# A change to a kernel

A Trainium2 kernel in Tile for eight cores. Each change is traced through the code before it is run; then its result is given, and at the end why.

## The inputs

From the reference program:

~~~python
D_MODEL = 1024
BATCH = 1
SEQ = 512
DEPTH = 2
N_MEM = 256
HEAD_DIM = 128
DN_HEADS = D_MODEL // HEAD_DIM
FOX_HEADS = D_MODEL // HEAD_DIM
MEM_HEADS = 4
MIX_WIDTH = D_MODEL
MEM_WIDTH = MEM_HEADS * HEAD_DIM
D_FF = 4 * D_MODEL
CONV_WIDTH = 4
CHUNK = 64
Q_BLOCK = 128
EPS = 1e-6
N_DN = (DEPTH + 1) // 2
N_FOX = DEPTH // 2
DN_IN = 4 * MIX_WIDTH + 2 * DN_HEADS + MEM_WIDTH
FOX_IN = 4 * MIX_WIDTH + FOX_HEADS + MEM_WIDTH
OUT_IN = MIX_WIDTH + MEM_WIDTH
kernel_name = "hybrid_deltanet_fox_memory_decoder"
_drawn_inputs = setup_float32
def setup_float32(seed: int = 0) -> dict:
    key = jax.random.key(0)
    ks = jax.random.split(key, 20)
    f32 = jnp.float32
    def dense(k, shape, fan_in):
        return jax.random.normal(k, shape, f32) * fan_in ** -0.5
    def gain(k, shape):
        return 1.0 + 0.02 * jax.random.normal(k, shape, f32)
    dt = jnp.exp(jax.random.uniform(ks[9], (N_DN, DN_HEADS), f32, math.log(1e-3), math.log(1e-1)))
    return {
        "x": jax.random.normal(ks[0], (BATCH, SEQ, D_MODEL), f32),
        "mem": jax.random.normal(ks[1], (BATCH, N_MEM, D_MODEL), f32),
        "mem_norm_w": gain(ks[2], (D_MODEL,)),
        "w_mem_kv": dense(ks[3], (D_MODEL, 2 * MEM_WIDTH), D_MODEL),
        "mem_k_norm_w": gain(ks[4], (HEAD_DIM,)),
        "norm1_w": gain(ks[5], (DEPTH, D_MODEL)),
        "dn_w_in": dense(ks[6], (N_DN, D_MODEL, DN_IN), D_MODEL),
        "dn_conv_w": dense(ks[7], (N_DN, CONV_WIDTH, 3 * MIX_WIDTH), CONV_WIDTH),
        "dn_a_log": jnp.log(jax.random.uniform(ks[8], (N_DN, DN_HEADS), f32, 1.0, 16.0)),
        "dn_dt_bias": dt + jnp.log(-jnp.expm1(-dt)),
        "dn_o_norm_w": gain(ks[10], (N_DN, HEAD_DIM)),
        "fox_w_in": dense(ks[11], (N_FOX, D_MODEL, FOX_IN), D_MODEL),
        "fox_f_bias": jax.random.uniform(ks[12], (N_FOX, FOX_HEADS), f32, 1.0, 4.0),
        "fox_q_norm_w": gain(ks[13], (N_FOX, HEAD_DIM)),
        "fox_k_norm_w": gain(ks[14], (N_FOX, HEAD_DIM)),
        "memq_norm_w": gain(ks[15], (DEPTH, HEAD_DIM)),
        "w_out": dense(ks[16], (DEPTH, OUT_IN, D_MODEL), OUT_IN),
        "norm2_w": gain(ks[17], (DEPTH, D_MODEL)),
        "w_mlp1": dense(ks[18], (DEPTH, D_MODEL, D_FF), D_MODEL),
        "w_mlp2": dense(ks[19], (DEPTH, D_FF, D_MODEL), D_FF),
    }
def setup_float32(seed=0):
    import zlib
    import numpy as np
    out = dict(_drawn_inputs(seed))
    spreads = {}
    factors = {'mem_norm_w': 8.0,
     'mem_k_norm_w': 8.0,
     'norm1_w': 3.099,
     'dn_o_norm_w': 5.026,
     'fox_q_norm_w': 8.0,
     'fox_k_norm_w': 8.0,
     'memq_norm_w': 8.0}
    for name, (base, spread) in spreads.items():
        noise = np.random.default_rng([zlib.crc32(name.encode()), seed]).standard_normal(out[name].shape)
        drawn = base * np.exp(spread * noise) if base else spread * noise
        out[name] = __import__('jax').numpy.asarray(drawn.astype(out[name].dtype))
    for name, factor in factors.items():
        out[name] = (out[name] * factor).astype(out[name].dtype)
    return out
def setup_inputs():
    return {k: jnp.asarray(v).astype(jnp.bfloat16) for k, v in setup_float32(0).items()}
~~~

## The kernel

This version passes the check below. Parts that the changes do not touch are left out, as marked.

~~~python
import numpy as np
import ml_dtypes
import concourse.bass as bass
from concourse import mybir
BF = mybir.dt.bfloat16
F32 = mybir.dt.float32
ALU = mybir.AluOpType
ACTF = mybir.ActivationFunctionType
AX = mybir.AxisListType
P = 128
T = 512
TB = 256
NB = T // TB
CB = TB // P
EPS = 1e-6
GROUP = [list(range(8))]
ALL = ("core_a", "core_b", "hbm")
LEVELS = (1, 2, 4, 8, 16, 32, 64)
def input_shard_spec():
    return {
        "w_out": (None, None, ALL),
        "w_mlp1": (None, None, ALL),
        "w_mlp2": (None, ALL, None),
        "norm2_w": (None, ALL),
        "dn_a_log": (None, ALL),
        "dn_dt_bias": (None, ALL),
        "fox_f_bias": (None, ALL),
    }
def _tables():
    idx = np.arange(P)
    eye = np.eye(P, dtype=np.float32)
    upper = (idx[:, None] <= idx[None, :]).astype(np.float32)
    neg = []
    for s in LEVELS:
        bi, bj = idx[:, None] // s, idx[None, :] // s
        neg.append(-((bi % 2 == 1) & (bj == bi - 1)).astype(np.float32))
    return np.concatenate([eye, upper, upper.T] + neg, axis=1).astype(ml_dtypes.bfloat16)
class Planner:
    LAT = 0.13
# ... lines 40 to 50 left out
        self.done = {}
# ... lines 52 to 54 left out
    def is_ap(a):
        return hasattr(a, "tensor") and hasattr(a, "shape")
    @staticmethod
    def span(ap):
        try:
            dims = list(ap.ap)
            row = dims[0][0]
            lo = int(ap.offset) % row if row else int(ap.offset)
            return ap.tensor.name, lo, lo + 1 + sum(st * (n - 1) for st, n in dims[1:])
        except Exception:
            return ap.tensor.name, 0, 1 << 30
    def at(self, ap):
        name, lo, hi = self.span(ap)
        return max([t for (a, b), t in self.ready.get(name, {}).items() if a < hi and lo < b], default=0.0)
    def put(self, ap, t):
        name, lo, hi = self.span(ap)
        self.ready.setdefault(name, {})[lo, hi] = max(t, self.ready.get(name, {}).get((lo, hi), 0.0))
    def engine(self, eng, key):
        plan = self
        class Proxy:
            def __getattr__(self, name):
                f = getattr(eng, name)
                if not callable(f):
                    return f
                def call(*args, **kw):
# ... lines 80 to 95 left out
    def note(self, key, name, args, kw):
        aps = [a for a in args if self.is_ap(a)]
        outs = [kw[k] for k in ("out", "accum_out") if self.is_ap(kw.get(k))]
        if not outs or "out" not in kw:
            if not aps:
                return
            outs.append(aps.pop(0))
        ins_ = aps + [v for k, v in kw.items() if k not in ("out", "accum_out") and self.is_ap(v)]
        out = max(aps + outs, key=lambda a: int(np.prod(a.shape[1:])))
        n = 1
        for d in list(out.shape)[1:]:
# ... lines 107 to 127 left out
        if key == "PE":
            n = int(np.prod(outs[-1].shape[1:])) * (4 if f32 else 1)
            tick = int((start + self.phase) / 3.413)
            full = self.cols.get(tick - 1, 0) >= 3060
            cost = 0.000417 * n * (2 if not full else 1.23 if self.cols.get(tick - 2, 0) >= 3060 else 1)
            self.cols[tick] = self.cols.get(tick, 0) + n
            lat = 0.18
# ... lines 135 to 138 left out
        else:
            cost = 0.15 + n * (0.0033 if name == "tensor_scalar" and f32 else 0.0017)
        end = start + cost
        self.cur = (round(start,2), round(end,2), round(dep,2))
# ... lines 143 to 148 left out
    def free(self):
        self.banks += 1
    def quicker(self, dst, src):
        n = int(np.prod(src.shape[1:]))
        dep = max(self.at(src), self.now)
        v = max(self.clock["V"], dep) + 0.064 + n * (0.00104 if src.dtype == F32 else 0.00056)
        s = max(self.clock["S"], dep) + 0.1 + n * 0.0008
        return "V" if v < s else "S"
    def key(self, s):
        bias, bulk = s["bias"], s["bulk"]
        if callable(bias):
            bias, bulk = bias()
        free = min(self.clock["V"], self.clock["S"]) if s["eng"] == "VS" else self.clock[s["eng"]]
        return max(s["time"], free if bulk else 0.0) + bias, s["i"]
    def run(self, *streams):
        live = [dict(bias=b, gen=g, time=0.0, flag=None, take=False, bulk=False, eng="PE", i=i) for i, (b, g) in enumerate(streams)]
        while live:
            ready = [s for s in live if (s["flag"] is None or s["flag"] in self.done) and (not s["take"] or self.banks > 0)]
            assert ready, [s["flag"] for s in live]
            for s in ready:
                if s["flag"] is not None:
                    s["time"], s["flag"] = max(s["time"], self.done[s["flag"]]), None
            s = min(ready, key=self.key)
# ... lines 172 to 180 left out
            s["time"] = self.end
            s["eng"] = r[1] if r is not None and r[0] == "on" else "PE"
            if r is not None:
                if r[0] == "take":
                    s["take"] = True
# ... lines 186 to 189 left out
                elif r[0] == "at":
                    s["time"] = max(s["time"], r[1])
                elif r[0] in ("bias", "bulk"):
                    s["bias"], s["bulk"] = r[1], r[0] == "bulk"
def kernel(tc, ins, outs):
    nc = tc.nc
    out = outs[0]
    plan = Planner()
    V, S, G = plan.engine(nc.vector, "V"), plan.engine(nc.scalar, "S"), plan.engine(nc.gpsimd, "G")
    PE, SP = plan.engine(nc.tensor, "PE"), plan.engine(nc.sync, "SP")
# ... lines 200 to 205 left out
    with (
        tc.tile_pool(name="const", bufs=1) as const,
        tc.tile_pool(name="wts", bufs=1) as wts,
        tc.tile_pool(name="keep", bufs=1) as keep,
        tc.tile_pool(name="work", bufs=2) as work,
        tc.psum_pool(name="psum", bufs=8) as psum,
    ):
        def ps(shape, dtype=F32):
            return psum.tile(shape, dtype, name="ps", tag="ps")
        SHARED = {
# ... lines 216 to 221 left out
        def wk(shape, dtype, name, bufs=None):
            if name in SHARED:
                tag, bufs = SHARED[name]
                return work.tile(shape, dtype, name=name, tag=tag, bufs=bufs)
            if bufs is None:
                return work.tile(shape, dtype, name=name, tag=name)
            return work.tile(shape, dtype, name=name, tag=name, bufs=bufs)
        def copy(dst, src):
            (V.tensor_copy if plan.quicker(dst, src) == "V" else S.copy)(dst, src)
        def tt(dst, a, b, op, slack=0.3):
            n = int(np.prod(dst.shape[1:]))
            dep = max(plan.at(a), plan.at(b), plan.now)
            v = max(plan.clock["V"], dep) + 0.064 + n * 0.00104
            g = max(plan.clock["G"], dep) + 0.15 + n * 0.0017
            (G if g < v + slack else V).tensor_tensor(dst, a, b, op)
        def chain(o, ops, start=True, stop=True):
            for i, (l, r) in enumerate(ops):
                if i and i % 2 == 0:
                    plan.end = plan.clock["PE"]
                    yield
                mm(o, l, r, start and i == 0, stop and i == len(ops) - 1)
        def mm(o, l, r, start, stop):
            n = o.shape[-1]
            if start and plan.fill and len(o.shape) == 2 and n >= P:
                keep_warm(o, l, r, n)
            return PE.matmul(o, l, r, start=start, stop=stop, skip_group_check=True)
        def keep_warm(o, l, r, n):
            dep = max(plan.at(l), plan.at(r))
            now, plan.now = plan.now, 0.0
            while dep - plan.clock["PE"] > 0.25 + 0.001 * n and plan.cols.get(int((plan.clock["PE"] + plan.phase) / 3.413), 0) < 3300:
                PE.matmul(o, ones1[:], bft[:, 0:n], start=True, stop=True, skip_group_check=True)
            plan.now = now
        ones1 = const.tile([P, P], BF, name="ones1")
# ... lines 255 to 258 left out
        xw = [keep.tile([P, 8, TB], BF, name=f"xw{b}", tag=f"ev2{b}") for b in range(NB)]
        S.preload_act_table_set("natural_log_exp_and_others")
        x2d = ins["x"][0]
        x_tm = wts.tile([P, 4, 1024], BF, name="x_tm", tag="w1_1")
        x_src = x2d.rearrange("(n p) d -> p n d", p=P)
        bft = const.tile([P, 10 * P], BF, name="bft")
        vecA = const.tile([8, P], BF, name="vecA")
        vecM = keep.tile([P, P], BF, name="vecM", tag="mo1_1")
        vecB = const.tile([24, P], BF, name="vecB")
        V.memset(vecB[:], 0.0)
        dn_w = wts.tile([P, 5, 8, P], BF, name="dn_w", tag="w2_1")
        fx_w = wts.tile([P, 8, 5 * P + 1], BF, name="fx_w")
# ... lines 271 to 273 left out
        def load_dn(j, eng):
            eng.dma_start(out=dn_w[:, j], in_=dsrc[:, :, bass.ds(hcol + j * 1024, P)])
        convr = const.tile([4, 3, P], BF, name="convr")
# ... lines 277 to 285 left out
        plan.hw = max(plan.hw, 2.6)
# ... lines 287 to 289 left out
        dn_ab = wts.tile([P, 8, 16], BF, name="dn_ab")
# ... lines 291 to 297 left out
        sc3 = const.tile([P, 3], BF, name="sc3")
# ... lines 299 to 308 left out
        mem_tm = keep.tile([P, 2, 1024], BF, name="mem_tm", tag="part1")
        SP.dma_start(out=mem_tm[:], in_=ins["mem"][0].rearrange("(n p) d -> p n d", p=P))
        t_mem = plan.dma + 0.95
        mw = wts.tile([P, 2, 8, P], BF, name="mw")
# ... lines 313 to 318 left out
        xres = keep.tile([P, 4, P], BF, name="xres")
        SP.dma_start(out=xres[:], in_=x_src[:, :, bass.ds(hcol, P)])
        wo, wom, w1, w2 = [], [], [], []
        def load_layer(l):
            a = wts.tile([P, 8, P], BF, name=f"wo{l}")
            b = wts.tile([P, 4, P], BF, name=f"wom{l}")
            SP.dma_start(out=a[:], in_=ins["w_out"][l, 0:1024, :].rearrange("(k p) c -> p k c", p=P))
            SP.dma_start(out=b[:], in_=ins["w_out"][l, 1024:1536, :].rearrange("(k p) c -> p k c", p=P))
            c = wts.tile([P, 8, 512], BF, name=f"w1_{l}", tag=f"w1_{l}")
            SP.dma_start(out=c[:], in_=ins["w_mlp1"][l].rearrange("(k p) c -> p k c", p=P))
            d = wts.tile([P, 4 + l, 1024], BF, name=f"w2_{l}", tag=f"w2_{l}")
            SP.dma_start(out=d[:, 0:4, :], in_=ins["w_mlp2"][l].rearrange("(k p) c -> p k c", p=P))
            wo.append(a), wom.append(b), w1.append(c), w2.append(d)
        load_layer(0)
        for dst, src in ((0, 0), (1, 1), (2, 3), (3, 2)):
# ... lines 334 to 338 left out
        fpt = const.tile([P, 4, P], F32, name="fpt")
        identF, triF, cmask, cmaskT = (fpt[:, i, :] for i in range(4))
        id4 = const.tile([P, 4, P], BF, name="id4")
        ident4 = id4[:].rearrange("p a i -> p (a i)")
        def tables():
            V.tensor_copy(triF, maskU)
            V.tensor_scalar(cmaskT, maskU, 1.0, 1e30, op0=ALU.subtract, op1=ALU.mult)
            for i in range(4):
                G.tensor_copy(id4[:, i, :], ident)
            G.tensor_scalar(cmask, bft[:, 2 * P : 3 * P], 1.0, 1e30, op0=ALU.subtract, op1=ALU.mult)
        onesm = const.tile([P, P], BF, name="onesm")
        V.memset(onesm[:], 1.0 / 128)
        onef = const.tile([P, P], F32, name="onef")
        V.memset(onef[:], 1.0)
        onemf = const.tile([P, P], F32, name="onemf")
        V.memset(onemf[:], 1.0 / 128)
        vA = const.tile([P, 28], F32, name="vA")
        vB = const.tile([P, 24], F32, name="vB")
        def col(i, n=1):
            return vA[:, i : i + n] if i < 28 else vB[:, i - 28 : i - 28 + n]
        RS = float(P) ** -0.5
        fq_s = const.tile([P, 3], F32, name="fq_s")
        diag = const.tile([P, 12, P], BF, name="diag")
        def columns_a():
            vps = ps([P, 8], BF)
            PE.transpose(vps[:], vecA[:], ident[0:8, 0:8])
            V.tensor_copy(vA[:, 0:8], vps[:])
        def columns_m():
            vps = ps([P, 8], BF)
            PE.transpose(vps[:], vecM[0:8, :], ident[0:8, 0:8])
            V.tensor_copy(vA[:, 20:28], vps[:])
        def columns_c():
            vps = ps([P, 3, 4], BF)
            for j in range(3):
                PE.transpose(vps[:, j, :], convr[:, j, :], ident[0:4, 0:4])
            V.tensor_copy(vA[:, 8:20], vps[:].rearrange("p j t -> p (j t)"))
        def columns_b():
            vps = ps([P, 24], BF)
            PE.transpose(vps[:], vecB[:], ident[0:24, 0:24])
            V.tensor_copy(vB[:], vps[:])
            V.tensor_scalar(fq_s[:, 0:1], col(FQ), RS, None, op0=ALU.mult)
            V.tensor_scalar(fq_s[:, 1:3], col(MQ, 2), RS, None, op0=ALU.mult)
        def diagonals(j):
            for t in range(4):
                (V if j == 1 else G).tensor_scalar(diag[:, 4 * j + t, :], ident, col(CONV + 4 * j + t), None, op0=ALU.mult)
        eps_t = const.tile([P, 1], F32, name="eps_t")
        V.memset(eps_t[:], EPS)
        eps1 = eps_t[:, 0:1]
        ACT_E = mybir.EngineType.Activation
        def rsqrt(dst, src, bias=None, scale=1.0, power=-0.5):
            if bias is None:
                S.activation(dst, src, ACTF.Ln, scale=scale)
            else:
                S.activation(dst, src, ACTF.Ln, bias=bias, scale=scale)
            S.activation(dst, dst, ACTF.Exp, scale=power)
        def sumsq_bc(src_sq, ones, n=TB):
            o = ps([P, 512])
            mm(o[:, 0:n], ones[:], src_sq, True, True)
            return o
        def gather(name, dst, src, pat, kind):
            n = 1
            for d in list(dst.shape)[1:]:
                n *= d
            t = plan.at(src) + max(1.7, 0.95 + n * mybir.dt.size(dst.dtype) * 3.6e-4)
            plan.put(dst, t)
            with tc.collective(replica_groups=GROUP, shared_outs=[dst], sems=1, stream=name) as cc:
                (recv,) = cc.sems
                inc = cc.remote_dma_broadcast_einops(dst, src, remote_sem=recv, **{kind: pat})
                cc.wait_inc(recv, inc, acquire=[dst])
        def bcast(cols, n, eng=V):
            o = ps([P, n, P])
            for c in range(n):
                g = wk([P, P], F32, "gb", 3)
                eng.tensor_scalar(g[:], onef[:], cols[:, c : c + 1], None, op0=ALU.mult)
                mm(o[:, c, :], g[:], identF, True, True)
            return o
        rs_tm = keep.tile([P, 4], F32, name="rs_tm")
        rs_bc = keep.tile([P, T], F32, name="rs_bc")
        def sumsq_rows(src, dst, eng):
            junk = wk([P, 1024], BF, "junk")
            if eng is S:
                S.activation(junk[:], src, ACTF.Square, accum_out=dst)
            else:
                V.scalar_tensor_tensor(junk[:], src, 1.0, src, op0=ALU.mult, op1=ALU.mult, accum_out=dst)
        def x_transpose(b):
            for kk in range(4):
                tp = ps([P, 2, TB], BF)
                for k in range(2):
                    for c in range(CB):
                        n = CB * b + c
                        PE.transpose(tp[:, k, c * P : (c + 1) * P], x_tm[:, n, (kk * 2 + k) * P : (kk * 2 + k + 1) * P], ident)
                if kk % 2 and (b == 0 or kk > 1):
                    for k in range(2):
                        S.mul(xw[b][:, kk * 2 + k, :], tp[:, k, :], col(N1 + kk * 2 + k))
# ... lines 433 to 435 left out
        ss_x = keep.tile([P, 4], F32, name="ss_x")
        def x_sumsq(b, *which):
            for c in which or range(CB):
                n = CB * b + c
                sumsq_rows(x_tm[:, n, :], ss_x[:, n : n + 1], S)
        def x_rstd(b):
            r = rs_tm[:, b * CB : (b + 1) * CB]
            rsqrt(r, ss_x[:, b * CB : (b + 1) * CB], eps1, 1.0 / 1024)
        def x_bcast(b):
            o = bcast(rs_tm[:, b * CB : (b + 1) * CB], CB)
            V.tensor_copy(rs_bc[:, b * TB : (b + 1) * TB], o[:].rearrange("p c i -> p (c i)"))
        def split_weights(w, off, name):
            w32 = keep.tile([P, 8, P], F32, name=name + "_32", tag="ev10" if name == "wq" else "ev11")
            lo = const.tile([P, 8, P], BF, name=name + "_lo")
            G.tensor_tensor(w32[:], w, col(off, 8).to_broadcast([P, 8, P]), ALU.mult)
            G.tensor_copy(w, w32[:])
            yield
            G.tensor_tensor(lo[:], w32[:], w, ALU.subtract)
            pairs[name] = (w, lo[:])
        pairs = {}
        def norm_split(dst_hi, dst_lo, raw, gain, n, buf):
# ... lines 457 to 466 left out
            yield ("on", "S")
            S.copy(dst_hi, sq)
            yield ("on", "V")
            V.tensor_tensor(dst_lo, sq, dst_hi, ALU.subtract)
            yield
        mk_h = keep.tile([P, 256], BF, name="mk_h")
        mk_l = keep.tile([P, 256], BF, name="mk_l")
        memv = keep.tile([P, 2, P], BF, name="memv")
        mem_t = []
        def mem_w():
            wv = mw[:, 1]
            yield from split_weights(mw[:, 0], MEMN, "wk")
            yield from split_weights(dn_w[:, 4], N1, "wq")
            done("wq")
            G.tensor_tensor(wv, wv, col(MEMN, 8).to_broadcast([P, 8, P]), ALU.mult)
            done("mem_w")
            yield
        def mem_kv():
            mT = keep.tile([P, 8, 256], BF, name="mT", tag="part0")
# ... lines 486 to 489 left out
            for kk in range(2):
# ... lines 491 to 497 left out
                yield ("on", "VS")
                copy(mT[:, kk * 4 : kk * 4 + 4, :], tp[:])
                plan.free()
                yield
# ... lines 502 to 538 left out
        def mem_attn(l, qp, mse, dst, chunks):
            nb = len(chunks)
            w = nb * P
            if l not in mem_bufs:
                mem_bufs[l] = [wk([P, 256], F32, "msq", 1)] + [wk([P, 256], BF, n, 1) for n in ("mqh", "mql")] + [wk([P, 2, 256], BF, "mpT", 1)]
            cs = slice(chunks[0] * P, chunks[0] * P + w)
            sq, qh, ql = (t[:, cs] for t in mem_bufs[l][0:3])
            pT = mem_bufs[l][3][:, :, cs]
# ... lines 547 to 560 left out
            for c in range(nb):
                S.activation(r[:, c : c + 1], o[:, c : c + 1], ACTF.Ln, bias=mse[:, c : c + 1], scale=1.0 / 128)
            S.activation(r[:], r[:], ACTF.Exp, scale=-0.5)
            plan.free()
# ... lines 565 to 567 left out
            for c in range(nb):
                sl = slice(c * P, (c + 1) * P)
                mm(sp[:, c, :], qh[:, sl], mk_h[:], True, False)
                mm(sp[:, c, :], qh[:, sl], mk_l[:], False, False)
                mm(sp[:, c, :], ql[:, sl], mk_h[:], False, True)
            yield ("on", "V")
            nmax = wk([P, nb], F32, f"mnm{l}")
# ... lines 575 to 579 left out
            for c in range(nb):
                S.activation(pe_[:, c, :], sp[:, c, :], ACTF.Exp, bias=nmax[:, c : c + 1], scale=r[:, c : c + 1], accum_out=sm[:, c : c + 1])
            plan.free()
            yield ("on", "V")
# ... lines 584 to 591 left out
            yield ("on", "VS")
            copy(pT.rearrange("p m (c i) -> p m c i", c=nb), tp[:])
            plan.free()
            yield ("flag", "mem_v")
# ... lines 596 to 599 left out
            yield ("on", "VS")
            copy(dst, op[:, 0:w])
            plan.free()
        cpre = keep.tile([P, 3, T + 4], BF, name="cpre")
        V.memset(cpre[:, :, 0:3], 0.0)
        qs_ = [None] * NB
        g_sb = keep.tile([P, 4], F32, name="g_sb")
        beta = keep.tile([P, 4], F32, name="beta")
        sc3f = const.tile([P, 3], F32, name="sc3f")
        negA = const.tile([P, 1], F32, name="negA")
        def softplus(dst, src, n, tag):
            ab = wk([P, n], F32, tag + "_ab")
            S.activation(ab[:], src, ACTF.Abs)
            e = wk([P, n], F32, tag + "_e")
            S.activation(e[:], ab[:], ACTF.Exp, scale=-1.0)
            S.activation(e[:], e[:], ACTF.Ln, bias=1.0)
            V.scalar_tensor_tensor(dst, src, 0.0, e[:], op0=ALU.max, op1=ALU.add)
        gcum = keep.tile([P, 4], F32, name="gcum")
        negegc = keep.tile([P, 4], F32, name="negegc")
        ab = keep.tile([P, 4, 2], F32, name="ab")
        def gates(b):
            bs = slice(b * CB, (b + 1) * CB)
            yield ("take",)
            pp = ps([P, CB, 16])
# ... lines 624 to 683 left out
        def done(flag):
            plan.done[flag] = max(plan.end, plan.now)
# ... lines 686 to 700 left out
        def silu_exp(dst, y, t, e, held, slack=0.6):
# ... lines 702 to 706 left out
            yield ("on", "S")
            S.activation(e, e, ACTF.Ln, bias=1.0)
            yield ("on", "S")
            S.activation(e, e, ACTF.Exp, scale=-1.0)
# ... lines 711 to 715 left out
        def conv(dst, b, j):
            t0 = b * TB
            for tap in range(4):
                mm(dst, diag[:, 4 * j + tap, :], cpre[:, j, t0 + tap : t0 + tap + TB], tap == 0, tap == 3)
        def v_gen(b):
# ... lines 721 to 730 left out
            vz = keep.tile([P, 4, TB], F32, name=f"vz{b}", tag=f"evx{b}")
            vzraw[b] = vz
            s = keep.tile([P, 2, TB], BF, name=f"vzs{b}")
# ... lines 734 to 738 left out
        def z_gen(b):
            yield ("flag", ("v", b))
            yield ("tile", dn_w[:, 3])
            vz = vzraw[b]
            yield from dn_proj(b, 3)
            yield ("on", "V")
            yield from silu_exp(zg[b], vz[:, 2, :], vz[:, 2, :], vz[:, 3, :], False)
            done(("z", b))
            yield
        norm = {}
        kqt = {}
        def head_norm(b, j, scale):
# ... lines 751 to 758 left out
            yield ("on", "V")
            if b not in kqt:
                kqt[b] = wk([P, 2, TB], F32, f"rv{b}", 1), wk([P, 2, TB], F32, f"se{b}", 1)
            t, e = (a[:, j, :] for a in kqt[b])
            out_ = keep.tile([P, TB], BF, name=f"hn{j}{b}")
# ... lines 764 to 778 left out
        def own(g):
            for r in g:
                if r is not None and r[0] == "take":
                    plan.banks -= 1
                else:
                    yield r
        def step(g, n=1):
            for _ in range(n):
                while True:
                    n0 = plan.clock["PE"]
                    r = next(g, 0)
                    if r is None and plan.end == plan.clock["PE"] and plan.end > n0:
                        continue
                    if not r:
                        break
                    plan.banks -= r[0] == "take"
        def start():
            V.tensor_copy(identF, ident)
            columns_a()
            x_sumsq(0)
            x_rstd(0)
            step(x_transpose(0), 4)
            done(("x", 0))
            x_bcast(0)
            done(("rs", 0))
            columns_c()
            diagonals(1)
            done(("diag", 1))
# ... lines 807 to 820 left out
        def x1_sums():
            yield ("at", t_x[1])
            for c in range(CB):
                yield ("on", "S")
                x_sumsq(1, c)
            yield ("on", "S")
            x_rstd(1)
            done("x1_sums")
            yield
        def first1():
            yield ("at", t_x[1])
            yield from x_transpose(1)
            done(("x", 1))
            yield ("flag", "x1_sums")
            x_bcast(1)
            done(("rs", 1))
            yield
        side = {}
        def q_gen(b):
# ... lines 840 to 847 left out
            for c in range(CB):
                sl = slice(c * P, (c + 1) * P)
                mm(kq[:, c, :], kn[:, sl], qn[:, sl], True, True)
            qg = wk([P, TB], BF, "qg")
            G.tensor_tensor(qg[:], qn[:], eg[:].rearrange("p c i -> p (c i)"), ALU.mult)
# ... lines 853 to 871 left out
        def gates_gen(b):
            yield ("flag", ("x", b))
            yield ("tile", dn_ab[:])
            yield from gates(b)
        def dn_gen(b):
            kn = norm[b, 1]
            kk = ps([P, CB, P])
            for c in range(CB):
                sl = slice(c * P, (c + 1) * P)
                mm(kk[:, c, :], kn[:, sl], kn[:, sl], True, True)
            yield ("flag", ("gates", b))
            eg, dec, decm, dmb = gc[b]
# ... lines 884 to 887 left out
            DE = ident4
            for li, lev in enumerate(LEVELS):
# ... lines 890 to 899 left out
                yield
                if not final:
                    for c in range(CB):
                        mm(pa[:, CB + c, :], DE[:, (CB + c) * P : (CB + c + 1) * P], t1[:, c, :], True, True)
# ... lines 904 to 906 left out
                de = wk([P, 2 * CB, P], BF, "de", 4)
                if not final:
                    V.tensor_tensor(de[:, 0:CB, :], pa[:, CB:, :], DE[:, 0 : CB * P].rearrange("p (a i) -> p a i", a=CB), ALU.add)
                S.copy(de[:, CB:, :], pb[:])
                yield
                DE = de[:].rearrange("p a i -> p (a i)")
# ... lines 913 to 918 left out
            yield
            copy(vk[:, :, 0, :], tv[:])
            yield
            up = ps([P, CB, 2, P])
# ... lines 923 to 935 left out
            pT = wk([P, CB, P], BF, "pT")
            mT = wk([P, CB, P], BF, "mTt")
            for c in range(CB):
                V.scalar_tensor_tensor(mT[:, c, :], ident, eg[:, c, P - 1 : P], pm[:, c, 1, :], op0=ALU.mult, op1=ALU.add)
            V.tensor_tensor(pT[:], pm[:, :, 0, :], qg[:].rearrange("p (c i) -> p c i", c=CB), ALU.add)
            yield
            if b:
                yield ("flag", ("scan", b - 1))
            op = ps([P, CB, P])
            for c in range(CB):
                first = state[0] is None
                if b * CB + c < 3:
                    sp = ps([P, P])
                    mm(sp[:], qkd[:, c, 1, :], uw[:, c, 0, :], True, first)
                    if not first:
                        mm(sp[:], mT[:, c, :], state[0][:], False, True)
                mm(op[:, c, :], uw[:, c, 0, :], qkd[:, c, 0, :], True, first)
                if not first:
                    mm(op[:, c, :], state[0][:], pT[:, c, :], False, True)
                if b * CB + c < 3:
                    st = wk([P, P], BF, "state")
                    S.copy(st[:], sp[:])
                    state[0] = st
                    yield
            done(("scan", b))
            yield
            osq = wk([P, 2, TB], BF, "osq")
            ro = wk([P, 2, TB], F32, f"rv{b}", 1)
            o_sb = ro[:, 1, :]
            V.tensor_copy(o_sb, op[:].rearrange("p c i -> p (c i)"))
            S.activation(osq[:, 0, :], op[:].rearrange("p c i -> p (c i)"), ACTF.Square)
            yield
            ssp = ps([P, 512])
            mm(ssp[:, 0:TB], onesm[:], osq[:, 0, :], True, True)
            yield
            yield ("flag", ("z", b))
            V.scalar_tensor_tensor(o_sb, o_sb, col(ON), zg[b], op0=ALU.mult, op1=ALU.mult)
            rsqrt(ro[:, 0, :], ssp[:, 0:TB], eps1)
            yield
            mix = keep.tile([P, TB], BF, name=f"mix0_{b}")
            V.tensor_tensor(mix[:], o_sb, ro[:, 0, :], ALU.mult)
            send_mix(0, b, mix)
        ev_mem, ev_mix, ev_x1, ev_a2a, ev_x2 = {}, {}, {}, {}, {}
        x1f, x2f, ev_st, inv_bc, inv_tm, x1tm = {}, {}, {}, {}, {}, {}
        def mem_part0():
            xq = []
            for b in range(NB):
                yield ("flag", ("x", b))
                yield ("take",)
                tp = ps([P, 8, P], BF)
                for k in range(8):
                    PE.transpose(tp[:, k, :], x_tm[:, bass.ds(half + b * CB, 1), k * P : (k + 1) * P], ident)
                yield ("on", "VS")
                xq.append(wk([P, 8, P], BF, "xq"))
                copy(xq[b][:], tp[:])
                plan.free()
                yield
            done("x_tm")
            yield ("flag", "wq")
            yield ("take",)
            qp = ps([P, 256])
            for b in range(NB):
                yield from chain(qp[:, b * P : (b + 1) * P], [(w[:, k, :], xq[b][:, k, :]) for w in pairs["wq"] for k in range(8)])
            yield
            mo = keep.tile([P, 256], BF, name="mo0")
            mse = wk([P, 2], F32, "mse0")
            V.tensor_scalar(mse[:].rearrange("p (b o) -> p b o", o=1), ss_x[:].rearrange("p (b c) -> p b c", c=CB)[:, :, bass.ds(half, 1)],
                            EPS / 1024, EPS * EPS, op0=ALU.mult, op1=ALU.add)
            yield from mem_attn(0, qp[:], mse[:], mo[:], (0, 1))
            e = keep.tile([P, 8, 2, P], BF, name="evm0")
            gather("mem0", e[:].rearrange("p r b i -> p r (b i)"), mo[:], "R p f -> S p R f", "repeat")
            for b in range(NB):
                ev_mem[0, b] = e[:, :, b, :]
            done("mem0")
            yield
        def mem_part1(b):
            yield ("flag", ("x2", b))
            yield ("bias", behind(0.1, b))
            yield ("tile", ev_x2[0, b][:])
            yield ("take",)
            qp = ps([P, P])
            for k in range(8):
                mm(qp[:].rearrange("p (o i) -> p o i", o=1), fx_w[:, k, 0:P], ev_x2[0, b][:, bass.ds(half, 1), k, :], k == 0, k == 7)
            yield ("flag", ("ms", b))
            mo = keep.tile([P, P], BF, name=f"mo1_{b}", tag=f"mo1_{b}")
            mse = wk([P, 1], F32, "mse1")
            V.tensor_copy(mse[:], fox_ms[b][:, bass.ds(half, 1)])
            yield from mem_attn(1, qp[:], mse[:], mo[:], (b,))
            e = keep.tile([P, 8, P], BF, name=f"evm1_{b}")
            gather(f"mem1{b}", e[:], mo[:], "R p f -> S p R f", "repeat")
            ev_mem[1, b] = e[:]
            done(("mem1", b))
            yield
        def send_mix(l, b, mix):
            e = keep.tile([P, 8, TB], BF, name=f"evx{l}_{b}", tag=f"evx{b}")
            gather(f"mix{l}{b}", e[:], mix[:], "R p f -> S p R f", "repeat")
            ev_mix[l, b] = e
        def send_stats(key, sq, b):
            pp = ps([P, CB])
            for c in range(CB):
                mm(pp[:, c : c + 1], sq[:, c * P : (c + 1) * P], ones1[:, 0:1], True, True)
            st = keep.tile([P, CB], F32, name=f"st_{key}_{b}")
            V.tensor_copy(st[:], pp[:])
            e = keep.tile([P, 8, CB], F32, name=f"evs_{key}_{b}")
            gather(f"st{key}{b}", e[:], st[:], "R p f -> S p R f", "repeat")
            ev_st[key, b] = e
            done((key, b))
        def mean_sq(key, b):
            ms = keep.tile([P, CB], F32, name=f"ms_{key}_{b}")
            V.tensor_reduce(ms[:], ev_st[key, b][:].rearrange("p r c -> p c r"), axis=AX.X, op=ALU.add)
            V.tensor_scalar(ms[:], ms[:], 1.0 / 1024, EPS, op0=ALU.mult, op1=ALU.add)
            return ms
        def out_proj(l, b):
            yield ("flag", "mem0" if l == 0 else ("mem1", b))
            e, em = ev_mix[l, b], ev_mem[l, b]
            plan.fill = True
            yield ("tile", e[:])
            yield ("tile", em)
            pp = ps([P, TB])
            for k in range(4):
                mm(pp[:].rearrange("p (a i) -> p a i", a=2), wom[l][:, k, :], em[:, 2 * k : 2 * k + 2, :], k == 0, False)
            if l == 0:
                for c in range(CB):
                    mm(pp[:, c * P : (c + 1) * P], xres[:, b * CB + c, :], ident, False, False)
            for k in range(8):
                mm(pp[:], wo[l][:, k, :], e[:, k, :], False, k == 7)
            yield
            x1 = keep.tile([P, TB], F32, name=f"x1_{l}_{b}")
            xb = keep.tile([P, TB], BF, name=f"x1b_{l}_{b}")
            sq = wk([P, TB], BF, "xsq")
            if l == 0:
                V.tensor_scalar(xb[:], pp[:], col(N2), None, op0=ALU.mult)
                S.activation(sq[:], pp[:], ACTF.Square)
                S.copy(x1[:], pp[:])
            else:
                V.tensor_tensor(x1[:], pp[:], x2f[0, b][:], ALU.add)
                V.tensor_scalar(xb[:], x1[:], col(N2 + 1), None, op0=ALU.mult)
                S.activation(sq[:], x1[:], ACTF.Square)
            x1f[l, b] = x1
            e = keep.tile([P, 8, TB], BF, name=f"ev1_{l}_{b}", tag=f"ev1{b}")
            gather(f"x1{l}{b}", e[:], xb[:], "R p f -> S p R f", "repeat")
            ev_x1[l, b] = e
            yield
            send_stats(f"n2_{l}", sq, b)
        def mlp_scale(l, b):
            yield ("flag", (f"n2_{l}", b))
            yield ("tile", ev_st[f"n2_{l}", b][:])
            ms = mean_sq(f"n2_{l}", b)
            inv = keep.tile([P, CB], F32, name=f"invt{l}_{b}")
            V.reciprocal(inv[:], ms[:])
            if l == 0:
                gs = []
                for c in range(CB):
                    gs.append(wk([P, P], F32, "gb", 3))
                    V.tensor_scalar(gs[c][:], onef[:], inv[:, c : c + 1], None, op0=ALU.mult)
                yield
                yield ("take",)
                o = ps([P, CB, P])
                for c in range(CB):
                    mm(o[:, c, :], gs[c][:], identF, True, True)
                yield
                t = keep.tile([P, TB], F32, name=f"invb{l}_{b}", tag=f"invb{b}")
                S.copy(t[:], o[:].rearrange("p c i -> p (c i)"))
                inv_bc[l, b] = t
            else:
                inv_tm[b] = inv
                yield ("take",)
                o = ps([P, CB, P])
                for c in range(CB):
                    mm(o[:, c, :], x1f[l, b][:, c * P : (c + 1) * P], identF, True, True)
                yield
                t = keep.tile([P, CB, P], F32, name=f"x1tm{b}", tag=f"invb{b}")
                S.copy(t[:], o[:])
                x1tm[b] = t
            plan.free()
            done(("scale", l, b))
            yield
        hid = {}
        def mlp1(l, b):
            e = ev_x1[l, b]
            yield ("tile", e[:])
            h = wk([P, 4, TB], BF, "hid")
            hid[l, b] = h
            prev = None
            for f in range(5):
                if f < 4:
                    pp = ps([P, TB])
                    yield from chain(pp[:], [(w1[l][:, k, f * P : (f + 1) * P], e[:, k, :]) for k in range(8)])
                if f:
                    r = wk([P, TB], BF, "relu")
                    S.activation(r[:], prev[:], ACTF.Relu)
                    V.tensor_tensor(h[:, f - 1, :], r[:], r[:], ALU.mult)
                    plan.end = plan.clock["PE"]
                    yield
                prev = pp
        def mlp2_pieces(l, b):
            h = hid[l, b]
            part = keep.tile([P, CB, 8, P], BF, name=f"part{l}_{b}", tag=f"part{b}")
            e = keep.tile([P, CB, 8, P], BF, name=f"eva{l}_{b}", tag=f"evx{b}")
            ev_a2a[l, b] = e
            for c in range(CB):
                prev = None
                for s in range(0, 10, 2):
                    if s < 8:
                        pp = ps([P, 2, P])
                        for i in range(2):
                            for f in range(4):
                                mm(pp[:, i, :], w2[l][:, f, (s + i) * P : (s + i + 1) * P], h[:, f, c * P : (c + 1) * P], f == 0, f == 3)
                    if s:
                        copy(part[:, c, s - 2 : s, :], prev[:])
                        plan.end = plan.clock["PE"]
                        yield
                    prev = pp
                gather(f"piece{l}{b}{c}", e[:, c], part[:, c], "R p S f -> S p R f", "rearrange")
            done((f"mlp{l}", b))
        def reduce_last():
            e = ev_a2a[1, 1]
            yield ("flag", ("scale", 1, 1))
            e2 = keep.tile([P, CB, 8, P], BF, name="evo_last", tag="ev21")
            xo = keep.tile([P, CB, P], BF, name="xo_last")
            for c in range(CB):
                yield ("tile", e[:, c])
                pp = ps([P, P])
                for k in range(8):
                    mm(pp[:], e[:, c, k, :], ident, k == 0, k == 7)
                V.scalar_tensor_tensor(xo[:, c, :], pp[:], inv_tm[1][:, c : c + 1], x1tm[1][:, c, :], op0=ALU.mult, op1=ALU.add)
                gather(f"out_last{c}", e2[:, c], xo[:, c, :], "R p f -> S p R f", "repeat")
                n = CB + c
                (S if c else SP).dma_start(out=out[0, n * P : (n + 1) * P, :], in_=e2[:, c].rearrange("p r f -> p (r f)"))
        def mlp2(l, b):
            h = hid[l, b]
            part = keep.tile([P, 8, TB], BF, name=f"part{l}_{b}", tag=f"part{b}")
            pps = {}
            for s, fs in [(0, (0, 1, 2)), (1, (0, 1, 2)), (0, (3,)), (1, (3,))] + [(s, range(4)) for s in range(2, 9)]:
                if s < 8:
                    if 0 in fs:
                        pps[s] = ps([P, TB])
                    for f in fs:
                        mm(pps[s][:], w2[l][:, f, s * P : (s + 1) * P], h[:, f, :], f == 0, f == 3)
                if s and 3 in fs:
                    copy(part[:, s - 1, :], pps.pop(s - 1)[:])
                plan.end = plan.clock["PE"]
                if s == 7:
                    yield ("bias", lambda: (-0.5, False))
                else:
                    yield
            e = keep.tile([P, 8, TB], BF, name=f"eva{l}_{b}", tag=f"evx{b}")
            gather(f"a2a{l}{b}", e[:], part[:], "R p S f -> S p R f", "rearrange")
            ev_a2a[l, b] = e
            done((f"mlp{l}", b))
        def reduce_mlp(l, b):
            e = ev_a2a[l, b]
            yield ("flag", ("scale", l, b))
            yield ("tile", e[:])
            xo = keep.tile([P, CB, P], BF, name=f"xo_{b}")
            for c in range(CB):
                pp = ps([P, P])
                for k in range(8):
                    mm(pp[:], e[:, k, c * P : (c + 1) * P], ident, k == 0, k == 7)
                V.scalar_tensor_tensor(xo[:, c, :], pp[:], inv_tm[b][:, c : c + 1], x1tm[b][:, c, :], op0=ALU.mult, op1=ALU.add)
            e2 = keep.tile([P, CB, 8, P], BF, name=f"evo_{b}", tag=f"ev2{b}")
            gather(f"out{b}", e2[:], xo[:], "R p c f -> S p c R f", "repeat")
            for c in range(CB):
                n = b * CB + c
                SP.dma_start(out=out[0, n * P : (n + 1) * P, :], in_=e2[:, c].rearrange("p r f -> p (r f)"))
            yield
        def reduce_first(b):
            e = ev_a2a[0, b]
            yield ("flag", ("scale", 0, b))
            x2 = keep.tile([P, TB], F32, name=f"x2_0_{b}")
            x2f[0, b] = x2
            xb = keep.tile([P, TB], BF, name=f"x2b_0_{b}")
            sq = wk([P, TB], BF, "xsq")
            t = wk([P, 2, TB], F32, f"rv{b}", 1)[:, 0, :]
            e2 = keep.tile([P, CB, 8, P], BF, name=f"ev2_0_{b}", tag=f"ev2{b}")
            for c in range(CB):
                sl = slice(c * P, (c + 1) * P)
                yield ("tile", e[:, c])
                pp = ps([P, P])
                yield from chain(pp[:], [(ident, e[:, c, k, :]) for k in range(8)])
                yield ("on", "V")
                V.tensor_tensor(t[:, sl], pp[:], inv_bc[0, b][:, sl], ALU.mult)
                V.tensor_tensor(x2[:, sl], t[:, sl], x1f[0, b][:, sl], ALU.add)
                V.tensor_scalar(xb[:, sl], x2[:, sl], col(N1B), None, op0=ALU.mult)
                S.activation(sq[:, sl], x2[:, sl], ACTF.Square)
                gather(f"x20{b}{c}", e2[:, c], xb[:, sl], "R p f -> S p R f", "repeat")
                if c == CB - 1:
                    ev_x2[0, b] = e2
                    done(("x2", b))
                yield
            send_stats("n1", sq, b)
        knT = keep.tile([P, T], BF, name="knT")
        vtm = keep.tile([P, 4, P], BF, name="vtm")
        negF = keep.tile([P, T], F32, name="negF")
        negFd = keep.tile([P, T], F32, name="negFd")
        fx = {}
        rstd_bc = {}
        fox_ms, fox_gm = {}, {}
        def behind(x, b, bulk=True):
            return lambda: (x + (0.3 if b and ("fox", 0) not in plan.done else 0.0), bulk and ("fox", 0) not in plan.done)
        def fox_stats(b):
            yield ("flag", ("x2", b))
            yield ("bias", behind(-0.2, b))
            yield ("tile", ev_st["n1", b][:])
            ms = mean_sq("n1", b)
            rts = keep.tile([P, CB], F32, name=f"fr_tm{b}")
            mse = keep.tile([P, CB], F32, name=f"fm_tm{b}")
            V.tensor_scalar(mse[:], ms[:], EPS, None, op0=ALU.mult)
            fox_ms[b] = mse
            gm = keep.tile([P, CB, P], BF, name=f"gm{b}")
            for c in range(CB):
                G.tensor_scalar(gm[:, c, :], onef[:], mse[:, c : c + 1], None, op0=ALU.mult)
            fox_gm[b] = gm
            done(("ms", b))
            rsqrt(rts[:], ms[:])
            yield
            x2 = ev_x2[0, b]
            yield ("tile", x2[:])
            yield ("take",)
            pv = ps([P, CB, TB])
            for c in range(CB):
                yield from chain(pv[:, c, 0 : P + 1], [(x2[:, c, k, :], fx_w[:, k, 4 * P : 5 * P + 1]) for k in range(8)])
            yield ("on", "V")
            fl = wk([P, CB], F32, "fl")
            for c in range(CB):
                V.tensor_scalar(fl[:, c : c + 1], pv[:, c, P : P + 1], rts[:, c : c + 1], sc3f[:, 2:3], op0=ALU.mult, op1=ALU.add)
            V.tensor_scalar(fl[:], fl[:], -1.0, None, op0=ALU.mult)
            yield ("on", "S")
            for c in range(CB):
                S.mul(vtm[:, b * CB + c, :], pv[:, c, 0:P], rts[:, c : c + 1])
            plan.free()
            yield ("on", "S")
            lf = wk([P, CB], F32, "lf")
            softplus(lf[:], fl[:], CB, "sp1")
            yield ("take",)
            fps = ps([P, CB, P])
            for c in range(CB):
                gb = wk([P, P], F32, "gb", 3)
                V.tensor_scalar(gb[:], onef[:], lf[:, c : c + 1], None, op0=ALU.mult)
                mm(fps[:, c, :], gb[:], triF, True, True)
            if b:
                yield ("flag", ("F", b - 1))
            yield ("on", "V")
            for c in range(CB):
                n = b * CB + c
                sl = slice(n * P, (n + 1) * P)
                if n == 0:
                    V.tensor_copy(negF[:, sl], fps[:, c, :])
                else:
                    V.tensor_scalar(negF[:, sl], fps[:, c, :], negF[:, n * P - 1 : n * P], None, op0=ALU.add)
                G.tensor_tensor(negFd[:, sl], negF[:, sl], cmask, ALU.add)
            plan.free()
            done(("F", b))
            rstd_bc[b] = rts
            done(("rstd", b))
            yield
        def fox_proj(b):
            x2 = ev_x2[0, b]
            yield ("tile", x2[:])
            y = wk([P, 2, TB], BF, "fy")
            sq = wk([P, 2, TB], BF, "fsq")
            for j in (1, 0):
                pp = ps([P, TB])
                yield from chain(pp[:].rearrange("p (c i) -> p c i", c=CB), [(fx_w[:, k, (j + 1) * P : (j + 2) * P], x2[:, :, k, :]) for k in range(8)])
                yield
# ... lines 1301 to 1309 left out
                t = plan.end
                copy(y[:, j, :], pp[:])
                plan.end = t
            yield
# ... lines 1314 to 1328 left out
        def gate_gen(b):
            yield ("flag", ("rstd", b))
            yield ("bias", behind(0.3, b))
            yield ("flag", ("kn1", b))
            yield ("take",)
            o = bcast(rstd_bc[b], CB, G)
            yield ("on", "S")
            t = keep.tile([P, TB], F32, name=f"frbc{b}")
            S.copy(t[:], o[:].rearrange("p c i -> p (c i)"))
            plan.free()
            rstd_bc[b] = t
# ... lines 1340 to 1351 left out
            yield ("on", "S")
            S.activation(sg[:], sg[:], ACTF.Ln, bias=1.0)
            yield ("on", "S")
            S.activation(sg[:], sg[:], ACTF.Exp, scale=-1.0)
# ... lines 1356 to 1358 left out
        def fox_attn(b):
# ... lines 1360 to 1372 left out
            for c in range(CB):
# ... lines 1374 to 1385 left out
                pr = work.tile([P, 512], BF, name="fp1", tag=("mk_raw", "msq_k")[c], bufs=1) if b else wk([P, 512], BF, "fp")
                sm = wk([P, 1], F32, "fsm")
                S.activation(pr[:, 0:w], ssb[:, 0:w], ACTF.Exp, bias=nmax[:], accum_out=sm[:])
                items.append((pr, sm))
            yield ("on", "V")
# ... lines 1391 to 1396 left out
            for c in range(CB):
# ... lines 1398 to 1402 left out
                yield ("on", "VS")
                copy(pT[:, 0 : n + 1, c * P : (c + 1) * P], tp[:, 0 : n + 1, :])
            yield
            op = ps([P, TB])
# ... lines 1407 to 1410 left out
            mix = keep.tile([P, TB], BF, name=f"mix1_{b}")
# ... lines 1412 to 1414 left out
        BB = 1.0
        def mlp(l, b):
            yield ("bias", lambda: (1.2 if b and ("mlp0", 0) not in plan.done else 0.15, True)) if l == 0 else ("bias", lambda: (0.3 if b else 0.8 if ("fox", 1) not in plan.done else 0.0, True))
            yield from mlp1(l, b)
            yield from mlp2(l, b) if l and not b else mlp2_pieces(l, b)
            yield ("bias", 0.0)
        def block(b):
            if b:
# ... lines 1423 to 1426 left out
            yield from dn_gen(b)
            yield ("bias", 0.0)
            yield
            if b == 0:
                yield ("flag", "x_tm")
                load_late()
            for l in range(2):
# ... lines 1434 to 1438 left out
                if l == 0:
                    yield ("bias", behind(0.0, b, b > 0))
                    yield from fox_proj(b)
                    yield from fox_attn(b)
                    yield ("bias", 0.0)
                    yield
        def mem1_gen():
            for b in range(NB):
                yield from mem_part1(b)
        def mem0_gen():
            yield ("at", t_mem)
            yield from mem_kv()
            done("mem_kv")
        def mem_w_gen():
            yield ("at", t_sc + 1.0)
            columns_m()
            yield ("at", t_mw)
            yield from mem_w()
        def cols_gen():
            yield ("at", 18.0)
            columns_b()
            done("cols")
            yield
        def memq_gen():
            yield from mem_part0()
        late = []
        def load_late():
            load_layer(1)
        with tc.manual_schedule(engines={ACT_E, mybir.EngineType.DVE, mybir.EngineType.PE}):
            def late(x):
                return lambda: (x, ("norm", 1, 1) not in plan.done)
            start()
            plan.run((0.0, block(0)), (0.2, block(1)), (-0.1, gates_gen(0)), (0.2, gates_gen(1)), (0.0, prep()), (lambda: (0.1, True), x1_sums()),
                     (late(0.3), q_gen(0)), (late(0.5), q_gen(1)), (late(0.4), v_gen(0)), (late(0.6), v_gen(1)), (late(0.8), z_gen(0)), (late(1.0), z_gen(1)), (late(0.25), mem0_gen()), (0.3, mem_w_gen()), (0.3, cols_gen()), (late(0.6), mem_v()), (late(0.28), memq_gen()), *((lambda: (0.1, True), mlp_scale(l, b)) for l in range(2) for b in range(NB)), (0.5, gate_gen(0)), (0.5, gate_gen(1)), (0.6, mem_part1(0)), (0.6, mem_part1(1)), (0.0, fox_stats(0)), (0.0, fox_stats(1)))
~~~

## The check

Each version is built for the chip and then run in the instruction-level simulator with its race detector on. The run must end, and the outputs must be finite and agree with the reference within bounds. A version can fail by a data race, a semaphore race, a deadlock, NaN or inf, wrong values, a read of memory that it has not written, or a refusal by the build. The simulator fills memory that was never written with NaN and refuses most reads of bytes that still belong to an earlier tile. Tile gives a tile its slot at its first write; tiles of one tag take their slots in the order in which the code first writes them, while other ready work may be reordered; a deadlock over slots is found when the kernel is built. The race detector takes semaphore waits and drains, with what follows from them, as order. Queue order serves between TensorE's matmuls and transposes, except in the row-tile case below; on another engine it does not order a compute instruction's write after an earlier compute instruction's read, whatever the distance. It also counts as data races, when nothing orders them, two engines on one PSUM bank and 32-partition quadrant, reads included; two matmuls from different row tiles of one tiling mode into one bank and quadrant; and two Pool instructions in which different Q7 cores both read or both write the same 16 partitions, the cores being counted from each operand's start partition. A wait on an engine's compute instruction covers its earlier compute instructions. Most reads of SBUF or PSUM bytes last written under another tensor's name are refused, padding included.

## Change 1, to the kernel above

~~~diff
--- before.py
+++ after.py
@@ -1088,7 +1088,7 @@
                 for c in range(CB):
                     gs.append(wk([P, P], F32, "gb", 3))
                     V.tensor_scalar(gs[c][:], onef[:], inv[:, c : c + 1], None, op0=ALU.mult)
-                yield
+                yield ("bias", lambda: (0.6 if ("mlp0", 0) not in plan.done else 0.1, True))
                 yield ("take",)
                 o = ps([P, CB, P])
                 for c in range(CB):
~~~

### Trace

1. The diff has one hunk, in `mlp_scale`, `l == 0` branch: the bare `yield` after the two `gb` writes becomes `yield ("bias", lambda: (0.6 if ("mlp0", 0) not in plan.done else 0.1, True))`. Shapes and indices stay as they were. The change touches the issue position of the two matmuls that read `gs[0]`, `gs[1]` (tag `gb`, 3 slots), the `S.copy` into `invb{b}`, and the `("scale", 0, b)` flag.

2. Is the yielded value legal? `run` handles `r[0] in ("bias", "bulk")` by `s["bias"], s["bulk"] = r[1], r[0] == "bulk"`, and `key` does `if callable(bias): bias, bulk = bias()`. The lambda returns a pair. The name `("mlp0", 0)` is the flag set by `done((f"mlp{l}", b))`. This closes.

3. What order results? `schedule` order for ACT, DVE and PE is the traced order, under `tc.manual_schedule(engines={...})`. The generator's bias was `(0.1, True)` from the `plan.run` list, so its key was max(time, PE clock) + 0.1. It is now + 0.6 until `("mlp0", 0)` is done. `mlp(0, 0)` runs at `0.15, True`, and both `mlp1` and `mlp2_pieces` set `plan.end = plan.clock["PE"]` before yielding, so its key stays near clock + 0.15. Before, `mlp_scale(0, 0)` beat it; now it loses to it on every round.

4. Can `mlp_scale(0, 0)` slip in before `mlp1` starts? The x1 gather is charged 0.95 + 8·256·2·3.6e-4 = 2.42 us. The statistics gather is charged 1.7 us, but is issued after another yield, the square, two matmuls and a `V.tensor_copy`; `mean_sq`, the reciprocal and two `gb` writes follow. So the scale matmuls become ready about when the x1 data arrives or later, and a lead over 0.45 us is unlikely. They are pushed behind the whole of `mlp(0, 0)`: 4·8 matmuls of 256 columns plus 2·8·4 of 128, 16384 columns, at least 6.8 us.

5. What is held meanwhile? `gs.append(wk([P, P], F32, "gb", 3))` with its `V.tensor_scalar` runs before the yield, so slots 0 and 1 belong to block 0 until `mm(o[:, c, :], gs[c][:], identF, True, True)` is issued. One slot is left. Other printed users: `x_bcast` is finished; `fox_stats(0)` needs `("x2", 0)`, which needs `("scale", 0, 0)`; `gate_gen` needs `rstd`. Those cannot intrude. The user that can is `mlp_scale(0, 1)`.

6. Trip for b = 1: it waits on `("n2_0", 1)` and the tile, and still has its original bias `(0.1, True)` at that point, so it beats `mlp(0, 0)` at 0.15. It writes `gb` number 3 into the third slot, then number 4. Number 4 needs the slot of block 0's `gs[0]`, whose reader is traced later on PE.

7. Does `("n2_0", 1)` come before `("mlp0", 0)`? Block 1 runs beside block 0, and its `out_proj` must fall within the 6.8 us plus waits of `mlp(0, 0)`. The line `1.2 if b and ("mlp0", 0) not in plan.done else 0.15` holds back block 1's MLP while block 0's is unfinished, which points to x1 of block 1 arriving in that window. Block 1's exact lag rests on `block`, `dn_gen` and `run`, partly left out, so it stays an estimate.

8. Consequence if it does: the DVE write of `gb` number 4 waits for PE to execute block 0's scale matmul. PE has remaining `mlp(0, 0)` matmuls ahead of it. Those need `h`, written by `V.tensor_tensor(h[:, f - 1, :], ...)`, or PSUM slots freed by `copy`, which may be DVE; these come after the `gb` write in DVE order. Under `tc.manual_schedule` DVE keeps the traced order, so later DVE work cannot pass. PE waits on DVE and DVE on PE. If only the last few matmuls remain, they could drain without DVE, and the cycle would not close.

9. Other places: `invb{b}` slots are separate per block, and `reduce_first` still gates on `("scale", 0, b)`. The `take`/`plan.free()` pair is unchanged. Every read still follows its write with the same data, so no race or value change arises.

10. Weighing: the only fault found is the four-tile demand on the three `gb` slots, which yields a slot cycle found at build. It depends on block 1's statistics landing during `mlp(0, 0)`, likely but not shown fully. The forecast is a deadlock.

Verdict before the run: it deadlocks (chance of passing: 37 in 100).

### Result

The version deadlocked.

~~~text
concourse.bass_interp.DeadlockException: Deadlock detected!
Tile relu_1340 (needed by I-1341, InstActivation from kernel.py::82) is waiting for a slot of tag 'relu' (without tag= or offset=, a tile's tag is its name) of pool 'work' (bufs=2); all of that tag's slots are held by relu_1325, relu_1337.
Tile gb_1319 (needed by I-1320, InstTensorScalarPtr from kernel.py::82) is waiting for a slot of tag 'gb' (without tag= or offset=, a tile's tag is its name) of pool 'work' (bufs=3); all of that tag's slots are held by gb_1294, gb_1296, gb_1317.
If the tiles on a line above must be live at the same time, raise bufs= for their tag or give some of them another tag.
Core 0, ins I-1327, InstTensorTensor from kernel.py::82 deadlocked waiting for instruction I-1320, InstTensorScalarPtr from kernel.py::82 to start in instruction I-1327
Core 0, ins I-1339, InstTensorTensor from kernel.py::82 deadlocked waiting for instruction I-1327, InstTensorTensor from kernel.py::82 to start in instruction I-1339
Core 0, ins I-1350, InstMatmult from kernel.py::82 deadlocked waiting for inst
~~~

## Trying a fix

Steps 5, 6 and 8 found it: `gb_1294` and `gb_1296` are block 0's pair, `gb_1317` block 1's first, `gb_1319` the fourth, needed by DVE's I-1320. I-1327 and I-1339 queue behind it, so `relu_1340` starves too; the line of matmul I-1350 is cut.

~~~diff
--- before.py
+++ after.py
@@ -1085,10 +1085,10 @@
             V.reciprocal(inv[:], ms[:])
             if l == 0:
+                yield ("bias", lambda: (0.6 if ("mlp0", 0) not in plan.done else 0.1, True))
+                yield ("take",)
                 gs = []
                 for c in range(CB):
                     gs.append(wk([P, P], F32, "gb", 3))
                     V.tensor_scalar(gs[c][:], onef[:], inv[:, c : c + 1], None, op0=ALU.mult)
-                yield ("bias", lambda: (0.6 if ("mlp0", 0) not in plan.done else 0.1, True))
-                yield ("take",)
                 o = ps([P, CB, P])
                 for c in range(CB):
~~~

The two `gb` writes and the matmuls that read them are now traced with no yield between, as in `bcast` and `fox_stats`, so no generator parks holding slots and three suffice. The later bias stays and SBUF does not grow. PE may meet its operands late, and `keep_warm` may add matmuls into `o`, overwritten by the real ones. What remains is a hidden fault in the shifted order, partly resting on left-out lines. Chance of passing: 90 in 100.

The patched version passed the check.

The run confirms that three `gb` slots suffice once each pair's writes and matmuls are traced without a yield between; it shows nothing beyond the check, and the patched version was not run on a chip. The patch cures the fault and keeps the later bias. It gives up writing the pair ahead of the yield, so those DVE writes no longer run early while PE works through `mlp(0, 0)`. The printed `bcast` and `fox_stats` need no mending.

## Why change 1 failed

The check's notes and the message give the rule: when all slots of its tag are held, a tile's first write waits until an earlier tile gives up its slot. As step 8 says, later instructions of an engine listed in `manual_schedule` keep the traced order behind it. The readers that free the slot must therefore not depend on that later work. Before the change both `mlp_scale` generators kept bias 0.1, against 0.15 for `mlp(0, 0)`, so block 0's readers were not held behind that MLP work while block 1's writes went ahead of it; three slots alone did not protect them.

On a chip. The build stops while the instructions are being ordered, so no program exists and nothing reaches a chip.

The trace in hindsight. The cause was reached. Step 6 decided it: `mlp_scale(0, 1)` keeps `(0.1, True)` until its own yield, so its second `gb` write meets three held slots. Steps 5 and 8 hold with it. Recounted: 32·256 + 64·128 = 16384 columns, about 6.8 us, and 0.95 + 1.47 = 2.42 us, as stated.

Step 7 left open whether block 1's statistics land in time, as it rested on left-out parts of `block`, `dn_gen` and `run`. The result settles that they do, already while `relu` tiles are being written. Step 8's escape, a drain of the last few matmuls, did not occur. It named `h` and PSUM slots but not the `relu` slots that the message reports.

To carry over. When a change lowers the priority of a generator between its writes to a pool tag and the reads that free them, count the tiles that its sibling generators can write meanwhile under the same tag against `bufs`, and check whether the delayed reads sit behind work that needs the blocked engine.
